# A change to a kernel

A Trainium2 kernel in raw Bass. Each change is traced through the code before it is run; then its result is given, and at the end why.

## The inputs

From the reference program:

~~~python
D_MODEL = 1024
BATCH = 1
SEQ = 256
DEPTH = 1
DEC_BATCH = 8
DEC_SEQ = 1
PAST_LEN = 2048
PAGE_SIZE = 128
RET_HEADS = 8
RET_DV = D_MODEL // RET_HEADS
RET_DK = RET_DV
RET_WIDTH = RET_HEADS * RET_DV
RET_CHUNK = 128
ROPE_BASE = 10000.0
RET_GN_EPS = 1e-5
RWKV_HEAD = 64
RWKV_HEADS = D_MODEL // RWKV_HEAD
RWKV_WIDTH = RWKV_HEADS * RWKV_HEAD
LORA_DECAY = max(32, int(round(D_MODEL ** 0.5 * 1.8 / 32)) * 32)
LORA_A = max(32, int(round(D_MODEL ** 0.5 * 1.8 / 32)) * 32)
LORA_G = max(32, int(round(D_MODEL ** 0.8 * 0.6 / 32)) * 32)
RWKV_GN_EPS = 64e-5
OFF_Q = 0
OFF_K = OFF_Q + RET_HEADS * RET_DK
OFF_V = OFF_K + RET_HEADS * RET_DK
OFF_GSW = OFF_V + RET_WIDTH
OFF_SHIFT = OFF_GSW + RET_WIDTH
N_SHIFT = 3 * RWKV_WIDTH + LORA_DECAY + LORA_A + LORA_G
OFF_GATE_A = OFF_SHIFT + N_SHIFT
OFF_GATE_B = OFF_GATE_A + D_MODEL
N_IN = OFF_GATE_B + D_MODEL
N_GROUPS = 4
EXPERTS_PER_GROUP = 8
N_EXPERTS = N_GROUPS * EXPERTS_PER_GROUP
TOP_K = 2
D_EXPERT = 256
~~~

The reference program's inputs, by name, type and shape:

~~~text
x_prompt: float32 [1, 256, 1024]
x_sample: float32 [8, 1, 1024]
state_ret: float32 [1, 8, 8, 128, 128]
state_rwkv: float32 [1, 8, 16, 64, 64]
state_shift: float32 [1, 8, 1024]
norm_mix: float32 [1, 1024]
w_in: float32 [1, 1024, 9504]
mu_shift: float32 [1, 3360]
ret_gn_w: float32 [1, 1024]
rwkv_w0: float32 [1, 1024]
rwkv_w2: float32 [1, 64, 1024]
rwkv_a0: float32 [1, 1024]
rwkv_a2: float32 [1, 64, 1024]
rwkv_g2: float32 [1, 160, 1024]
rwkv_k_k: float32 [1, 1024]
rwkv_k_a: float32 [1, 1024]
rwkv_r_k: float32 [1, 16, 64]
rwkv_lnx_w: float32 [1, 1024]
rwkv_lnx_b: float32 [1, 1024]
w_out: float32 [1, 1024, 1024]
norm_ffn: float32 [1, 1024]
router_group_w: float32 [1, 1024, 4]
router_group_b: float32 [1, 4]
router_expert_w: float32 [1, 1024, 32]
router_expert_b: float32 [1, 32]
expert_w_gate: float32 [1, 32, 1024, 256]
expert_w_up: float32 [1, 32, 1024, 256]
expert_w_down: float32 [1, 32, 256, 1024]
norm_final: float32 [1024]
~~~

## The kernel

This version passes the check below. Parts that the changes do not touch are left out, as marked.

~~~python
from contextlib import ExitStack
import numpy as np
import concourse.bass as bass
from concourse import mybir
ALU = mybir.AluOpType
ACT = mybir.ActivationFunctionType
F32 = mybir.dt.float32
F32R = mybir.dt.float32r
I32 = mybir.dt.int32
AX_X = mybir.AxisListType.X
P = 128
D = 1024
KT = D // P
TP = 256
TT = TP // P
B = 8
T = TP + B
# ... lines 18 to 20 left out
HD = 64
C = 64
NCH = TP // C
PAST = 2048
NG, EPG = 4, 8
NE = NG * EPG
DE = 256
CAP = 32
QE = 4
# ... lines 30 to 32 left out
RING = 19
STAGES = 3 * NQ
PIECES = QE * STAGES
EARLY = 10
# ... lines 37 to 53 left out
LOGW_C = -0.5 * float(np.exp(-0.5))
# ... lines 55 to 63 left out
    scale = P ** -0.5
# ... lines 65 to 74 left out
        for tt in range(TT):
# ... lines 76 to 144 left out
        self.top = nc.sbuf_top
        self.ring = nc.alloc_sbuf_tensor_at("ring", [P, RING * PIECE], F32, offset=nc.sbuf_top - 4 * RING * PIECE)
    def place(self, j):
        at = RING - 1 - j % RING
# ... lines 149 to 154 left out
def hybrid_moe_step(nc, a, o, k):
    w_in = a["w_in"][0].rearrange("(k p) c -> p k c", p=P)
    with ExitStack() as top:
        keep = {}
        def alloc(ctx, table, name, shape, dt=F32, side=None):
            table[name] = ctx.enter_context(nc.sbuf_tensor(name, shape, dt, side=side))
            return table[name]
        sem = Semaphores(nc)
        banks = top.enter_context(nc.psum_tensor("banks", [P, 8, 512], F32))
        psum = [banks[:, n] for n in range(8)]
        keep["banks"] = banks
        cst = {}
        for n in ("ident", "tri", "ones", "slot"):
            alloc(top, cst, "c_" + n, list(k[n].shape))
        x = alloc(top, keep, "x", [P, 3, D])
        xn = alloc(top, keep, "xn", [P, 3, D])
# ... lines 171 to 176 stand in the diff
        for n, handle in enumerate(early):
            sem.named[f"early{n}"] = handle
        moe_phase(nc, a, o, k, alloc, sem, psum, cst, keep, pieces)
        sem.next_phase()
def mixer_phase(nc, a, o, k, w_in, alloc, sem, psum, cst, keep, pieces, early):
    with ExitStack() as ctx:
        sb = {}
        def buf(name, shape):
            return alloc(ctx, sb, name, shape)
# ... lines 186 to 189 left out
        ident, one64, mean64, mean128 = (cst["c_" + n] for n in ("ident", "one64", "mean64", "mean128"))
        eps = keep["eps"]
        gbc = buf("gbc", [P, D])
        NROW = 5
        merged = buf("merged", [P, KT, T])
        sv, vsm = buf("sv", [P, P // B, B]), buf("vsm", [P, B])
        svt = buf("svt", [NROW * B, P])
        vbc = buf("vbc", [P, NROW, B, HD])
        st, prod = buf("st", [P, B, HD]), buf("prod", [P, B, HD])
        sa = buf("sa", [P, B])
        sy, syc, sysq, syr = (buf(nm, [P, KT, B]) for nm in ("sy", "syc", "sysq", "syr"))
# ... lines 201 to 211 left out
        wall = buf("wall", [P, KT, KT * P])
# ... lines 213 to 215 left out
        pr = xroom[:, 0:16 * C].rearrange("p (u n c) -> p u n c", u=4, n=4)
        la = xroom[:, 16 * C:24 * C].rearrange("p (u n c) -> p u n c", u=4, n=2)
        nroom = keep["xn"][:].rearrange("p t d -> p (t d)")
        at2w, at4w = (nroom[:, n * 8 * C:(n + 1) * 8 * C].rearrange("p (u n c) -> p u n c", u=4, n=2) for n in range(2))
# ... lines 220 to 237 left out
        stat = alloc(pro, sb, "stat", [P, 3, 4])
# ... lines 239 to 241 left out
        mult, add, sub = ALU.mult, ALU.add, ALU.subtract
        def mm(pe, out, lhsT, rhs, start, stop, loose=False):
            return nc.tensor.matmul(out, lhsT, rhs, start=start, stop=stop, skip_group_check=loose)
# ... lines 245 to 378 left out
        ygate, ybias = buf("ygate", [P, TP]), buf("ybias", [P, TP])
        mshift = [front_buf(f"mshift{n}", [P, TX + 1]) for n in range(3)]
        r, kx, vx = front_tok("r"), front_tok("kx"), tok("vx")
        thw, tha, gg = front_tok("thw"), front_tok("tha"), front_tok("gg")
# ... lines 383 to 393 left out
        a2, a4, nt, nn = (buf(nm, [P, 4, C]) for nm in ("a2", "a4", "nt", "nn"))
# ... lines 395 to 400 left out
        ycg, yt = buf("ycg", [P, TP]), buf("yt", [P, TP])
# ... lines 402 to 404 left out
        zst = [buf(f"zst{n}", [P, HD]) for n in range(NCH)]
        zout = buf("zout", [HD, 2, HD])
        ys, yc, ysq, yrs = tok("ys"), tok("yc"), tok("ysq"), tok("yrs")
# ... lines 408 to 413 left out
        os_ = ys
        osq, ors, oc = tok("osq"), tok("ors"), tok("oc")
        pj = [psum[0], psum[1]]
        M = psum[2:8]
# ... lines 418 to 421 left out
        def c4(x):
            return x[:, 0:4 * C].rearrange("p (u c) -> p u c", u=4)
        def beside(b, width, at=0, step=None):
            step = step or width
            return lambda ps, u: banks[ps, 2 + b + u % 2, u // 2 * step + at:u // 2 * step + at + width]
        def heads(b, width):
            return banks[:, 2 + b:4 + b, 0:2 * width].rearrange("p h (t c) -> p t h c", t=TT)
        def by_heads(x):
            return x.rearrange("p (t h) c -> p t h c", h=2)
# ... lines 431 to 442 left out
        def done(eng, name, i):
            eng.wait_ge(sem(name), i + 1)
        def past(eng, name, n):
            eng.wait_ge(sem(name), n)
# ... lines 447 to 476 left out
        def pe_pass(pe, i, n, wst):
            front, back = i is not None, n is not None
            late = back and not (isinstance(n, int) and n == 1)
            def meanwhile(kk_):
                if not front:
                    if kk_ == 0:
                        pe.wait_ge(sem("ga_tanh"), KT)
# ... lines 484 to 491 stand in the diff
                project(pe, i, U_RK, 1)
# ... lines 493 to 495 left out
            if back:
# ... lines 497 to 503 left out
                for t in range(TT):
                    for m, src in ((0, bt), (2, kt)):
                        for par in range(2):
                            at = slice(t * P + par * C, t * P + par * C + C)
# ... lines 508 to 510 left out
                for t in range(TT):
                    for par in range(2):
                        at = slice(t * P + par * C, t * P + par * C + C)
# ... lines 514 to 519 stand in the diff
                project(pe, i, U_R, 0)
                project(pe, i, U_R, 1)
            if back:
# ... lines 523 to 530 left out
                by_chunk(pe, lambda ps, u: c4(M[4])[ps, u, :], lambda ps, u: pr[ps, u, 2, :],
                         lambda ps, u: tmk[ps, u // 2, 2, HALF[u % 2]]).then_inc(sem("inverse_mm"), 1)
            if front:
# ... lines 534 to 557 stand in the diff
                mm(pe, pj[1][:, 0:T], one64[:], kks[:], True, True).then_inc(sem("projected"), 1)
                project(pe, i, U_Q, 0)
            if back:
# ... lines 561 to 563 left out
                by_chunk(pe, lambda ps, u: c4(M[0])[ps, u, :], lambda ps, u: a8i[ps, u, :], lambda ps, u: w2s[ps, u, :]).then_inc(sem("inverse_mm"), 1)
                past(pe, "rhs_ready", n)
                past(pe, "o_sq", n)
                mm(pe, M[4][:, 0:T], mean128[:], osq[:], True, True).then_inc(sem("ovar_mm"), 1)
# ... lines 568 to 574 stand in the diff
# ... lines 575 to 579 left out
                if late:
                    settle(pe)
# ... lines 582 to 588 stand in the diff
# ... lines 589 to 593 left out
# ... lines 594 to 600 stand in the diff
                settle(pe)
# ... lines 602 to 608 stand in the diff
# ... lines 609 to 644 left out
            for c in range(1, NCH):
                if back:
# ... lines 647 to 657 left out
                    for h in range(2):
                        hs = slice(HD * h, HD * h + HD)
# ... lines 660 to 671 stand in the diff
            if front:
# ... lines 673 to 680 left out
                nc.tensor.transpose(M[0][:, 0:P], krx[:].rearrange("p j r -> p (j r)"), ident[:])
# ... lines 682 to 689 stand in the diff
# ... lines 690 to 708 left out
                mm(pe, M[0][:, 0:T], mean128[:], os_[:], True, True).then_inc(sem("omean_mm"), 1)
        wst = {n: front_buf("wst_" + n, [P, P]) for n in ("w", "a", "ga", "gb")}
        def act_pass(act, i, n):
# ... lines 712 to 714 left out
            def y_root(m, bank):
                past(act, "yvar_mm", m)
                A.activation(yrs[:, 0:TP], bank[:, 0:TP], ACT.Sqrt, bias=eps[:, 1:2]).then_inc(sem("y_root"), 1)
# ... lines 718 to 772 left out
            if front:
# ... lines 774 to 779 left out
                A.activation(thg[:], pj[1][:, 0:T], ACT.Tanh, scale=0.5).then_inc(sem("gs_tanh"), 1)
            if back:
                past(act, "y_mm", n)
                for par in range(2):
                    last = A.copy(ys[:, 0:TP].rearrange("p (t a c) -> p t a c", t=TT, a=2)[:, :, par, :],
                                  YB[par][:, 0:TT * C].rearrange("p (t c) -> p t c", t=TT))
# ... lines 786 to 792 stand in the diff
                done(act, "kv8_mm", i)
                A.copy(ks8[:], M[0][:, 0:2 * P].rearrange("p (n c) -> p n c", n=2)).then_inc(sem("ks8_ready"), 1)
            if back:
                past(act, "yc_ready", n)
                A.activation(ysq[:, 0:TP], yc[:, 0:TP], ACT.Square).then_inc(sem("y_sq"), 1)
            if front:
# ... lines 799 to 805 stand in the diff
                A.copy(stp[:], M[4][:, 0:P]).then_inc(sem("stp_ready"), 1)
                done(act, "o_mm", i)
                A.copy(os_[:], M[5][:, 0:T]).then_inc(sem("o_copy"), 1)
                done(act, "svt_mm", i)
                last_pass(act, "scr_sent", 16 * i)
                A.copy(svt[:], M[1][0:NROW * B, 0:P]).then_inc(sem("svt_ready"), 1)
                projected(act, i, U_GB)
# ... lines 813 to 846 stand in the diff
                dve.wait_ge(sem("row_prod"), 2 * n + (at - 2))
# ... lines 848 to 850 left out
            def self_wait(name):
                done(dve, name, i)
# ... lines 853 to 878 left out
            if back:
# ... lines 880 to 885 left out
                for h in range(2):
                    last = V.tensor_tensor(la[:, h::2, :, :], M[2 + h][:, 0:TT * C].rearrange("p (t c) -> p t c", t=TT).unsqueeze(2).broadcast_to([P, TT, 2, C]),
# ... lines 888 to 912 stand in the diff
                V.tensor_tensor(kmod[:], kmod[:], kx[:], mult).then_inc(sem("kmod_ready"), 1)
                self_wait("lp_ready")
                V.tensor_tensor(lpx[:], lp[:], thw[:], sub).then_inc(sem("lpx_ready"), 1)
            if front:
                mix(2, "v", vx, U_RV)
            if back:
                inverse(dve, "a8", n)
                V.tensor_tensor(by_heads(a8i), heads(4, C), eye2, add).then_inc(sem("a8i_ready"), 1)
# ... lines 921 to 924 left out
            if back:
# ... lines 926 to 931 stand in the diff
                dve.wait_ge(sem("kk_step"), i * 3 + 1)
                V.reciprocal(kkn[:], kkn[:]).then_inc(sem("kk_step"), 1)
            if back:
                inverse(dve, "nt", n)
                V.tensor_copy(by_heads(nt[:]), heads(2, C)).then_inc(sem("nt_copy"), 1)
# ... lines 937 to 942 stand in the diff
                inverse(dve, "n2", n)
# ... lines 944 to 949 stand in the diff
# ... lines 950 to 973 left out
            for c in range(NCH):
# ... lines 975 to 979 left out
                if front:
# ... lines 981 to 987 left out
                    elif c == 2:
# ... lines 989 to 1000 stand in the diff
            if front:
# ... lines 1002 to 1005 left out
                V.tensor_tensor(vdiag[:], ks8[:, 1:2, :].broadcast_to([P, 2, P]), pair[:].unsqueeze(2).broadcast_to([P, 2, P]), mult).then_inc(sem("vdiag_ready"), 1)
# ... lines 1007 to 1022 left out
            if back:
# ... lines 1024 to 1038 stand in the diff
                self_wait("gates_ready")
# ... lines 1040 to 1047 stand in the diff
                V.scalar_tensor_tensor(out=ybias[:], in0=bonus[:, 0:TP], scalar=par("lnx_b"), in1=gg[:, 0:TP], op0=add, op1=mult)
                V.tensor_copy(spost[:, 0, bass.ds(i, 1), :].rearrange("p o b -> p (o b)"), bonus[:, TP:T])
                V.tensor_copy(spost[:, 1, bass.ds(i, 1), :].rearrange("p o b -> p (o b)"), gg[:, TP:T]).then_inc(sem("front_end"), 1)
# ... lines 1051 to 1082 left out
            def then(ins):
                count[0] += 1
                ins.then_inc(sem("state_step"), 1)
                pool.wait_ge(sem("state_step"), n * STEPS + (count[0] - STEPS))
# ... lines 1087 to 1107 left out
            pool.sem_inc(sem("rows_free"), 1)
# ... lines 1109 to 1113 left out
        def out_pass(eng, i, n):
# ... lines 1115 to 1120 left out
            if i is not None:
                settle(eng)
                done(eng, "stp_ready", i)
                eng.dma_start(o["ret_p"][0, 0][bass.ds(i, 1)].rearrange("o k v -> (o k) v"), stp[:]).then_inc(sem("stp_sent"), 16)
                settle(eng)
                done(eng, "snew_ready", i)
# ... lines 1127 to 1144 stand in the diff
                if s < KT:
                    projected(sp, KT - 1, use)
                    sp.dma_start(wall[:, s, :], wo[:, s, :]).then_inc(sem("wout_in"), 16)
            spread_rows(sp, KT)
            early_pieces(sp)
            sp.wait_ge(sem("y_mm"), KT)
            sp.dma_start(keep["x"][:, 0:2, :], a["x_prompt"][0].rearrange("(t p) d -> p t d", p=P)).then_inc(sem("x2_in"), 16)
            sp.dma_start(keep["x"][0:B, 2, :], a["x_sample"].rearrange("b t d -> (b t) d")).then_inc(sem("x2_in"), 16)
            sp.dma_start(gbc[:], a["norm_ffn"].partition_broadcast(P)).then_inc(sem("x2_in"), 16)
            sp.wait_ge(sem("x2_in"), 48)
        def early_pieces(sp):
# ... lines 1156 to 1158 left out
            sp.wait_ge(sem("stp_sent"), 16 * KT)
# ... lines 1160 to 1194 stand in the diff
            def then(ins):
# ... lines 1196 to 1211 stand in the diff
            def chan(m):
                return parc[:, PX[m], :].unsqueeze(2).broadcast_to([P, KT, B])
            then(V.tensor_tensor(syc[:], syc[:], chan("lnx_w"), mult))
            then(V.tensor_tensor(syc[:], syc[:], chan("lnx_b"), add))
# ... lines 1216 to 1228 stand in the diff
                sp_pass(sp, 0)
# ... lines 1230 to 1233 left out
            def _(pool):
# ... lines 1235 to 1243 left out
                pool.sem_inc(sem("rows_free"), 1)
                state_in(pool, 0)
                out_pass(pool, 0, None)
                with pool.Fori(1, KT) as i:
                    state_pass(pool, i)
# ... lines 1249 to 1254 stand in the diff
            @block.scalar
# ... lines 1256 to 1280 left out
def moe_phase(nc, a, o, k, alloc, sem, psum, cst, keep, pieces):
    mult, add, sub = ALU.mult, ALU.add, ALU.subtract
    SIZE = [P, P, B]
    with ExitStack() as ctx:
        sb = {}
        def buf(name, shape, dt=F32):
            return alloc(ctx, sb, name, shape, dt)
        ident, tri, ones, slot = (cst["c_" + n] for n in ("ident", "tri", "ones", "slot"))
        x, xn, stat, eps = keep["x"], keep["xn"], keep["xstat"], keep["eps"]
        alloc(ctx, sb, "ring_room", [P, RING * PIECE], side="right")
        place = pieces.place
# ... lines 1292 to 1310 stand in the diff
        gmask = buf("gmask", [P, 3, NG])
        gexp, gsum = buf("gexp", [P, 3, NG]), buf("gsum", [P, 3, 4])
# ... lines 1313 to 1325 left out
        def rows(tt):
# ... lines 1327 to 1337 left out
        with nc.Block() as block:
            def half_in(sp, j, src, hf, name):
                hc = slice(hf * 512, (hf + 1) * 512)
                sp.dma_start(place(j).rearrange("p (k f) -> p k f", f=D)[:, :, hc],
                             src.rearrange("(p k) f -> p k f", p=P)[:, :, hc]).then_inc(sem(name), 16)
            def load_round(sp, rnd):
# ... lines 1344 to 1355 left out
                for j in range(LAST, PIECES):
# ... lines 1357 to 1367 stand in the diff
                with sp.If(n_rounds > 1):
# ... lines 1369 to 1371 left out
                sp.dma_start(gfin, a["norm_final"].rearrange("(o d) -> o d", o=1).partition_broadcast(P)).then_inc(sem("gfin_in"), 16)
# ... lines 1373 to 1382 left out
                return n_rounds
# ... lines 1384 to 1393 stand in the diff
                mm = nc.tensor.matmul
                for kk in range(KT):
                    for tt in range(2):
                        at = (kk % 2) * TP + tt * P
# ... lines 1398 to 1409 stand in the diff
                        pe.wait_ge(sem("xnt_samples"), 1)
# ... lines 1411 to 1503 left out
                def last_scatter(n, hf):
                    pe.wait_ge(sem("scat_add"), 6 * n + AHEAD["scat_add"])
                    pe.wait_ge(sem(f"y_copy{hf}"), n + (1 + AHEAD[f"y_copy{hf}"]))
                    for tt in ORDER:
                        mm(end_bank(tt, hf)[rows(tt), :], SW[(NQ - 1) % 2][:, cols(tt)], ysb[:, hf * 512:(hf + 1) * 512], start=True, stop=True).then_inc(sem("scat_mm"), 1)
                loop(pe, one_round)
# ... lines 1510 to 1519 stand in the diff
                act.wait_ge(sem("gdiff_ready"), 1)
# ... lines 1521 to 1563 left out
            def _(dve):
                V = nc.vector
                step = [0]
                def then(ins):
# ... lines 1568 to 1577 stand in the diff
                V.memset(pos[:], 0.0)
                V.memset(lg[:], 0.0)
                V.tensor_scalar(slotm[:], slot[:, 0:CAP], -NOT_HERE, None, add)
                V.memset(gpad[:], -3.0e38)
# ... lines 1582 to 1594 stand in the diff
                for tt in range(3):
                    last = V.tensor_tensor(lg[rows(tt), tt, :], psum[0][rows(tt), tt * 64:tt * 64 + NG + NE], rb[rows(tt), :], add)
# ... lines 1597 to 1729 left out
~~~

## The check

Each version is built for the chip and then run in the instruction-level simulator with its race detector on. The run must end, and the outputs must be finite and agree with the reference within bounds. A version can fail by a data race, a semaphore race, a deadlock, NaN or inf, wrong values, a read of memory that it has not written, or a refusal by the build. The simulator fills memory that was never written with NaN and refuses most reads of bytes that still belong to an earlier tile.

## Change 1, to the kernel above

~~~diff
--- before.py
+++ after.py
@@ -171,6 +171,8 @@
         stat = alloc(top, keep, "xstat", [P, 3, 4])
         eps = alloc(top, keep, "eps", [P, 4])
         pieces = Pieces(nc, a)
+        alloc(top, keep, "rw", [P, KT, NG + NE])
+        alloc(top, keep, "rb", [P, NG + NE])
         early = [top.enter_context(nc.semaphore(f"early{n}")) for n in range(-(-EARLY // QE))]
         mixer_phase(nc, a, o, k, w_in, alloc, sem, psum, cst, keep, pieces, early)
         sem.next_phase()
@@ -484,8 +486,12 @@
                         pe.wait_ge(sem("gb_tanh"), KT)
                         pe.wait_ge(sem("wout_in"), 16 * KT)
                         pe.wait_ge(sem("prompt_merged"), KT - 2)
-                    if kk_ < KT - 2:
-                        w_out_part(pe, 0, [kk_])
+                    if kk_ == KT - 2:
+                        pe.wait_ge(sem("prompt_merged"), KT - 1)
+                    w_out_part(pe, 0, [kk_])
+            def second_tile(kk_):
+                if not front:
+                    w_out_part(pe, 1, [kk_])
             if front:
                 project(pe, i, U_RK, 0)
             if front:
@@ -514,6 +520,7 @@
                         for h, hs in enumerate(HALF):
                             last = mm(pe, M[2 + h][HALF[par], t * C:(t + 1) * C], ar[hs, t, 0, par * C:par * C + C], bt[hs, at], True, True)
                 last.then_inc(sem("prod"), 1)
+                meanwhile(0)
             if front:
                 bank_free(pe, i, U_A)
                 mm(pe, pj[0][:, 0:T], wst["a"][:], lwa[:], True, True).then_inc(sem("projected"), 1)
@@ -534,24 +541,21 @@
                 project(pe, i, U_RV, 0)
             if back:
                 settle(pe)
-                past(pe, "a2_copy", n)
-                past(pe, "w0_ready", n)
                 past(pe, "at2_copy", n)
                 past(pe, "a2i_ready", n)
                 by_chunk(pe, beside(2, C, 0, P), lambda ps, u: a2[ps, u, :], lambda ps, u: at2w[ps, u, 0, :], 0, 1).then_inc(sem("inverse_mm"), 1)
                 by_chunk(pe, beside(0, C), lambda ps, u: at2w[ps, u, 0, :], lambda ps, u: a2[ps, u, :], 0, 1).then_inc(sem("inverse_mm"), 1)
                 by_chunk(pe, beside(2, C, C, P), lambda ps, u: a2i[ps, u, :], lambda ps, u: at2w[ps, u, 1, :], 0, 1).then_inc(sem("inverse_mm"), 1)
-                meanwhile(0)
+                meanwhile(1)
             if front:
                 project(pe, i, U_RV, 1)
             if back:
                 settle(pe)
                 past(pe, "at4_copy", n)
-                past(pe, "a4_copy", n)
                 past(pe, "a4i_ready", n)
                 by_chunk(pe, beside(4, C), lambda ps, u: at4w[ps, u, 0, :], lambda ps, u: a4[ps, u, :], 1, 0).then_inc(sem("inverse_mm"), 1)
                 by_chunk(pe, beside(2, C), lambda ps, u: a4i[ps, u, :], lambda ps, u: at4w[ps, u, 1, :], 1, 0).then_inc(sem("inverse_mm"), 1)
-                meanwhile(1)
+                meanwhile(2)
             if front:
                 bank_free(pe, i, U_KK)
                 done(pe, "kk_sq", i)
@@ -568,7 +572,7 @@
                 if late:
                     past(pe, "y_sq", n - 1)
                     mm(pe, M[5][:, 0:TP], mean64[:], ysq[:, 0:TP], True, True).then_inc(sem("yvar_mm"), 1)
-                meanwhile(2)
+                meanwhile(3)
             if front:
                 project(pe, i, U_Q, 1)
             if back:
@@ -582,7 +586,7 @@
                     past(pe, "y_root", n - 1)
                 by_chunk(pe, beside(4, P), lambda ps, u: w3[ps, u, :],
                          lambda ps, u: rhs[ps, u].rearrange("p a b -> p (a b)"), 0, 1).then_inc(sem("inverse_mm"), 1)
-                meanwhile(3)
+                meanwhile(4)
             if front:
                 project(pe, i, U_K, 0)
             if back:
@@ -594,7 +598,7 @@
                 past(pe, "nti_ready", n)
                 past(pe, "x0_copy", n)
                 by_chunk(pe, beside(2, P), lambda ps, u: nti[ps, u, :], lambda ps, u: x0[ps, u, :], 1, 0).then_inc(sem("inverse_mm"), 1)
-                meanwhile(4)
+                meanwhile(5)
             if front:
                 project(pe, i, U_K, 1)
             if back:
@@ -602,7 +606,7 @@
                 past(pe, "n2i_ready", n)
                 past(pe, "y1_copy", n)
                 by_chunk(pe, lambda ps, u: v4(M[1])[ps, u, :], lambda ps, u: n2i[ps, u, :], lambda ps, u: y1[ps, u, :]).then_inc(sem("inverse_mm"), 1)
-                meanwhile(5)
+                meanwhile(6)
             if front:
                 bank_free(pe, i, U_G)
                 mm(pe, pj[0][:, 0:T], wst["ga"][:], lga[:], True, False)
@@ -660,12 +664,17 @@
                         last = mm(pe, YB[par][hs, t * C:(t + 1) * C], zst[c - 1][hs, :], q[hs, c * C:(c + 1) * C], False, True, True)
                     if c == NCH - 1:
                         last.then_inc(sem("y_mm"), 1)
+                    second_tile(c - 1)
                 if front:
                     project(pe, i, U_GS if c < 3 else U_GA, (c - 1) % 2)
             if back:
                 settle(pe)
                 past(pe, f"state{NCH - 1}", n)
-                nc.tensor.transpose(M[0][0:HD, 0:P], zst[NCH - 1][:], ident[:]).then_inc(sem("zt_mm"), 1)
+                nc.tensor.transpose(M[0 if front else 5][0:HD, 0:P], zst[NCH - 1][:], ident[:]).then_inc(sem("zt_mm"), 1)
+                if not front:
+                    pe.wait_ge(sem("rows_free"), KT + 1)
+                    mm(pe, M[4][:, 0:KT * B], mean64[:], sy[:].rearrange("p k b -> p (k b)"), True, True).then_inc(sem("symean"), 1)
+                    second_tile(NCH - 1)
                 past(pe, "y_copy", n)
                 mm(pe, M[1][:, 0:TP], mean64[:], ys[:, 0:TP], True, True).then_inc(sem("ymean_mm"), 1)
                 past(pe, "zt_copy", n)
@@ -682,8 +691,12 @@
                 nc.tensor.transpose(M[0][:, P:2 * P], vrx[:].rearrange("p j r -> p (j r)"), ident[:]).then_inc(sem("kv8_mm"), 1)
                 project(pe, i, U_GA, 1)
             if not front:
+                second_tile(NCH)
+                pe.wait_ge(sem("sysq_ready"), 1)
+                mm(pe, M[4][:, KT * B:2 * KT * B], mean64[:], sysq[:].rearrange("p k b -> p (k b)"), True, True).then_inc(sem("syvar"), 1)
+                past(pe, "zt_copy", n)
                 past(pe, "y_sq", n)
-                mm(pe, M[2][:, 0:TP], mean64[:], ysq[:, 0:TP], True, True).then_inc(sem("yvar_mm"), 1)
+                mm(pe, M[5][:, 0:TP], mean64[:], ysq[:, 0:TP], True, True).then_inc(sem("yvar_mm"), 1)
             if front:
                 done(pe, "sc_ready", i)
                 done(pe, "kvt_copy", i)
@@ -786,7 +799,10 @@
                 last.then_inc(sem("y_copy"), 1)
                 past(act, "zt_mm", n)
                 act.wait_ge(sem("zout_free"), n)
-                A.copy(zout[:], M[0][0:HD, 0:P].rearrange("p (h c) -> p h c", h=2)).then_inc(sem("zt_copy"), 1)
+                A.copy(zout[:], M[0 if front else 5][0:HD, 0:P].rearrange("p (h c) -> p h c", h=2)).then_inc(sem("zt_copy"), 1)
+            if not front:
+                act.wait_ge(sem("syc_ready"), 1)
+                A.activation(sysq[:], syc[:], ACT.Square).then_inc(sem("sysq_ready"), 1)
             if front:
                 done(act, "kvt_mm", i)
                 A.copy(kvt[:], v4(M[3])).then_inc(sem("kvt_copy"), 1)
@@ -799,7 +815,9 @@
                 projected(act, i, U_GA)
                 A.activation(ga[:], pj[0][:, 0:T], ACT.Tanh, scale=0.5).then_inc(sem("ga_tanh"), 1)
             if not front:
-                y_root(n, M[2])
+                act.wait_ge(sem("syvar"), 1)
+                A.activation(syr[:].rearrange("p k b -> p (k b)"), M[4][:, KT * B:2 * KT * B], ACT.Sqrt, bias=eps[:, 1:2]).then_inc(sem("syroot"), 1)
+                y_root(n, M[5])
             if front:
                 done(act, "stp_mm", i)
                 last_pass(act, "stp_sent", i * 16)
@@ -813,34 +831,34 @@
                 A.activation(gb[:], pj[1][:, 0:T], ACT.Tanh, scale=0.5).then_inc(sem("gb_tanh"), 1)
                 done(act, "oc_ready", i)
                 A.activation(osq[:], oc[:], ACT.Square).then_inc(sem("o_sq"), 1)
+        def prompt_tile(m):
+            return merged[:, bass.ds(m - 1, 1), 0:TP].rearrange("p o t -> p (o t)")
+        def y_inverse(dve, m):
+            past(dve, "y_root", m)
+            nc.vector.reciprocal(yrs[:, 0:TP], yrs[:, 0:TP]).then_inc(sem("y_step"), 1)
+        def y_merge(dve, m):
+            dve.wait_ge(sem("y_step"), m * 2 - 1)
+            nc.vector.tensor_tensor(yt[:], ycg[:], yrs[:, 0:TP], mult).then_inc(sem("y_step"), 1)
+            dve.wait_ge(sem("y_step"), m * 2)
+            nc.vector.tensor_tensor(prompt_tile(m), prompt_tile(m), yt[:], add).then_inc(sem("prompt_merged"), 1)
         def dve_pass(dve, i, n):
             V = nc.vector
             front, back = i is not None, n is not None
             late = back and not (isinstance(n, int) and n == 1)
-            def prompt_tile(m):
-                return merged[:, bass.ds(m - 1, 1), 0:TP].rearrange("p o t -> p (o t)")
             def norm_part(c):
                 if c == 0:
                     past(dve, "o_root", n)
-                    V.reciprocal(ors[:], ors[:]).then_inc(sem("o_inv"), 1)
+                    V.reciprocal(ors[:], ors[:]).then_inc(sem("o_step"), 1)
                 elif c == 1:
-                    past(dve, "o_inv", n)
-                    V.tensor_tensor(oc[:], oc[:], ors[:], mult).then_inc(sem("on"), 1)
-                    past(dve, "on", n)
+                    dve.wait_ge(sem("o_step"), n * 2 - 1)
+                    V.tensor_tensor(oc[:], oc[:], ors[:], mult).then_inc(sem("o_step"), 1)
+                    dve.wait_ge(sem("o_step"), n * 2)
                     V.tensor_tensor(prompt_tile(n), oc[:, 0:TP], sg[:, 0:TP], mult)
                     V.tensor_tensor(spost[:, 2, bass.ds(n - 1, 1), :].rearrange("p o b -> p (o b)"), oc[:, TP:T], sg[:, TP:T], mult).then_inc(sem("ret_out"), 1)
                 elif late and c == 2:
-                    y_inverse(n - 1)
+                    y_inverse(dve, n - 1)
                 elif late:
-                    y_merge(n - 1)
-            def y_inverse(m):
-                past(dve, "y_root", m)
-                V.reciprocal(yrs[:, 0:TP], yrs[:, 0:TP]).then_inc(sem("y_inv"), 1)
-            def y_merge(m):
-                past(dve, "y_inv", m)
-                V.tensor_tensor(yt[:], ycg[:], yrs[:, 0:TP], mult).then_inc(sem("y_step"), 1)
-                past(dve, "y_step", m)
-                V.tensor_tensor(prompt_tile(m), prompt_tile(m), yt[:], add).then_inc(sem("prompt_merged"), 1)
+                    y_merge(dve, n - 1)
             c2 = "p (t c) -> p t c"
             def row_sum(at):
                 out = sa[:] if at == 1 else sy[:, bass.ds(n - 1, 1), :].rearrange("p o b -> p (o b)")
@@ -888,25 +906,24 @@
                                            mlo[:].unsqueeze(1).broadcast_to([P, TT, 2, C]), mult)
                 last.then_inc(sem("l_masked"), 1)
                 past(dve, "masked", n)
-                V.tensor_tensor(at2w[:, :, 1, :], pr[:, :, 0, :], cst["c_id64"][:].unsqueeze(1).broadcast_to([P, 4, C]), add).then_inc(sem("w0_ready"), 1)
+                V.tensor_tensor(at2w[:, :, 1, :], pr[:, :, 0, :], cst["c_id64"][:].unsqueeze(1).broadcast_to([P, 4, C]), add)
             if front:
                 done(dve, "w_tanh", i)
-                V.tensor_scalar(thw[:], thw[:], LOGW_C, LOGW_C, mult, add).then_inc(sem("lw_ready"), 1)
+                V.tensor_scalar(thw[:], thw[:], LOGW_C, LOGW_C, mult, add)
                 done(dve, "a_tanh", i)
                 V.tensor_scalar(tha[:], tha[:], 0.5, 0.5, mult, add).then_inc(sem("a_ready"), 1)
             if back:
                 inverse(dve, "a2", n)
-                V.tensor_copy(a2[:], c4(M[0])).then_inc(sem("a2_copy"), 1)
+                V.tensor_copy(a2[:], c4(M[0]))
                 V.tensor_tensor(a2i[:], c4(M[0]), eye, add).then_inc(sem("a2i_ready"), 1)
             if front:
                 mix(0, "r", r, U_R)
-                self_wait("lw_ready")
+                self_wait("a_ready")
                 V.tensor_tensor_scan(lp[:], scanm[:], thw[:], 0.0, mult, add).then_inc(sem("lp_ready"), 1)
-                self_wait("a_ready")
                 V.tensor_scalar(kmod[:], tha[:], par("k_a"), par("om_ka"), mult, add).then_inc(sem("km_part"), 1)
             if back:
                 inverse(dve, "a4", n)
-                V.tensor_copy(by_heads(a4[:]), heads(0, C)).then_inc(sem("a4_copy"), 1)
+                V.tensor_copy(by_heads(a4[:]), heads(0, C))
                 V.tensor_tensor(by_heads(a4i), heads(0, C), eye2, add).then_inc(sem("a4i_ready"), 1)
             if front:
                 self_wait("km_part")
@@ -926,6 +943,8 @@
                 inverse(dve, "w3", n)
                 V.tensor_copy(w3, c4(M[0])).then_inc(sem("w3_ready"), 1)
                 row_sum(1)
+                if not front:
+                    norm_part(0)
             if front:
                 done(dve, "kk_root", i)
                 V.tensor_scalar(kkn[:], kkn[:], 1e-12, None, ALU.max).then_inc(sem("kk_step"), 1)
@@ -937,6 +956,8 @@
                 V.tensor_tensor(by_heads(nti[:]), heads(2, C), eye2, add).then_inc(sem("nti_ready"), 1)
                 inverse(dve, "x0", n)
                 V.tensor_copy(by_heads(x0[:]), heads(4, P)).then_inc(sem("x0_copy"), 1)
+                if not front:
+                    norm_part(2)
             if front:
                 rotary("q", U_Q, (0, 1), qr)
             if back:
@@ -944,6 +965,9 @@
                 V.tensor_tensor(by_heads(n2i[:]), heads(0, C), eye2, add).then_inc(sem("n2i_ready"), 1)
                 inverse(dve, "y1", n)
                 V.tensor_copy(by_heads(y1), heads(2, P)).then_inc(sem("y1_copy"), 1)
+                if not front:
+                    norm_part(1)
+                    norm_part(3)
             if front:
                 self_wait("q_rope")
                 rotary("k", U_K, (2, 3), kr)
@@ -989,12 +1013,15 @@
                         V.tensor_tensor(bt[:], ba[:, 0:TP], en[:, 0:TP], mult)
                     else:
                         V.tensor_tensor(kt[:], kmod[:, 0:TP], en[:, 0:TP], mult).then_inc(sem("abkr_ready"), 1)
-                if back:
+                if back and front:
                     norm_part(c)
             if front:
                 done(dve, "sc_mm", i)
                 dve.wait_ge(sem("rdec_in"), 16 * (i + 1))
                 V.tensor_tensor(sc[:], M[4][:, 0:TP + P], rdec[:], mult).then_inc(sem("sc_ready"), 1)
+            if not front:
+                dve.wait_ge(sem("symean"), 1)
+                V.tensor_tensor(syc[:].rearrange("p k b -> p (k b)"), sy[:].rearrange("p k b -> p (k b)"), M[4][:, 0:KT * B], sub).then_inc(sem("syc_ready"), 1)
             if back:
                 past(dve, "ymean_mm", n)
                 V.tensor_tensor(yc[:, 0:TP], ys[:, 0:TP], M[1][:, 0:TP], sub).then_inc(sem("yc_ready"), 1)
@@ -1024,15 +1051,13 @@
                 past(dve, "yc_ready", n)
                 V.tensor_tensor(ycg[:], yc[:, 0:TP], ygate[:], mult).then_inc(sem("ycg_ready"), 1)
                 past(dve, "ret_out", n)
-                V.tensor_tensor(prompt_tile(n), prompt_tile(n), ybias[:], add).then_inc(sem("bias_in"), 1)
-            if not front:
-                past(dve, "ycg_ready", n)
-                y_inverse(n)
-                y_merge(n)
+                V.tensor_tensor(prompt_tile(n), prompt_tile(n), ybias[:], add)
             if front:
                 if back:
                     past(dve, f"state{NCH - 1}", n)
                 V.tensor_copy(epc[:], ep[:, C - 1:TP:C])
+                done(dve, "omean_mm", i)
+                V.tensor_tensor(oc[:], os_[:], M[0][:, 0:T], sub).then_inc(sem("oc_ready"), 1)
                 done(dve, "gb_tanh", i)
                 V.tensor_scalar(ga[:], ga[:], 0.25, 0.25, mult, add)
                 V.tensor_scalar(gb[:], gb[:], 0.5, 0.5, mult, add).then_inc(sem("gates_ready"), 1)
@@ -1040,8 +1065,6 @@
                 self_wait("gs_silu")
                 V.scalar_tensor_tensor(out=sg[:], in0=sg[:], scalar=par("gn_w"), in1=ga[:], op0=mult, op1=mult)
                 V.tensor_tensor(gg[:], gg[:], gb[:], mult).then_inc(sem("rgate_ready"), 1)
-                done(dve, "omean_mm", i)
-                V.tensor_tensor(oc[:], os_[:], M[0][:, 0:T], sub).then_inc(sem("oc_ready"), 1)
                 self_wait("rgate_ready")
                 self_wait("bonus_sum")
                 V.tensor_scalar(ygate[:], gg[:, 0:TP], par("lnx_w"), None, mult)
@@ -1127,18 +1150,21 @@
                 eng.dma_start(o["ret_s"][0].rearrange("b h k v -> k h b v")[:, bass.ds(i, 1), :, :].rearrange("k o b v -> k (o b) v"), snew).then_inc(sem("snew_sent"), 16)
         scr_rows = nc.dram_tensor("scr_rows", [2, NROW, B, HD], F32, kind="Internal").ap()
         SIZE = [P, P, B]
+        junk, scaled = (vbc[:, n:n + 2].rearrange("p m b k -> p (m b k)") for n in (0, 2))
+        OUT = ((psum[0], psum[1]), (M[2], M[0]))
         def w_out_part(pe, tt, kks):
             rows = slice(0, SIZE[tt])
             for kk_ in kks:
                 for hf in range(2):
-                    last = mm(pe, psum[2 * tt + hf][rows, :], merged[:, kk_, tt * P:tt * P + SIZE[tt]], wall[:, kk_, hf * 512:(hf + 1) * 512],
+                    last = mm(pe, OUT[tt][hf][rows, :], merged[:, kk_, tt * P:tt * P + SIZE[tt]], wall[:, kk_, hf * 512:(hf + 1) * 512],
                               kk_ == 0, kk_ == KT - 1, True)
             return last
         def w_out_samples(pe):
             for kk_ in range(KT):
                 for c in range(4):
-                    mm(pe, psum[4][c * 32:c * 32 + B, 0:D // 4], merged[:, kk_, TP:T], wall[:, kk_, c * (D // 4):(c + 1) * (D // 4)],
-                       kk_ == 0, kk_ == KT - 1, True)
+                    last = mm(pe, M[3][c * 32:c * 32 + B, 0:D // 4], merged[:, kk_, TP:T], wall[:, kk_, c * (D // 4):(c + 1) * (D // 4)],
+                              kk_ == 0, kk_ == KT - 1, True)
+            last.then_inc(sem("so_mm"), 1)
         def sp_tail(sp):
             wo = a["w_out"][0].rearrange("(k p) c -> p k c", p=P)
             for use, s in slot_of.items():
@@ -1160,35 +1186,34 @@
             sp.wait_ge(sem("snew_sent"), 16 * KT)
             for j in range(EARLY):
                 pieces.load(sp, j).then_inc(early[j // QE], 16)
+            rw, rb = keep["rw"], keep["rb"]
+            sp.dma_start(rw[:, :, 0:NG], a["router_group_w"][0].rearrange("(p k) c -> p k c", p=P)).then_inc(early[-1], 16)
+            sp.dma_start(rw[:, :, NG:NG + NE], a["router_expert_w"][0].rearrange("(p k) c -> p k c", p=P)).then_inc(early[-1], 16)
+            sp.dma_start(rb[:, 0:NG], a["router_group_b"].partition_broadcast(P)).then_inc(early[-1], 16)
+            sp.dma_start(rb[:, NG:NG + NE], a["router_expert_b"].partition_broadcast(P)).then_inc(early[-1], 16)
         def pe_tail(pe):
-            past(pe, "yc_ready", KT)
-            w_out_part(pe, 1, range(KT - 2))
-            pe.wait_ge(sem("prompt_merged"), KT - 1)
-            for tt in range(TT):
-                w_out_part(pe, tt, [KT - 2])
+            w_out_part(pe, 1, [KT - 3])
+            w_out_part(pe, 1, [KT - 2])
+            past(pe, "zt_copy", KT)
+            pe.wait_ge(sem("merged_all"), 1)
+            w_out_samples(pe)
             pe.wait_ge(sem("prompt_merged"), KT)
             w_out_part(pe, 0, [KT - 1]).then_inc(sem("wo_mm"), 1)
             w_out_part(pe, 1, [KT - 1]).then_inc(sem("wo_mm"), 1)
-            pe.wait_ge(sem("rows_free"), KT + 1)
-            mm(pe, psum[7][:, 0:KT * B], mean64[:], sy[:].rearrange("p k b -> p (k b)"), True, True).then_inc(sem("symean"), 1)
-            pe.wait_ge(sem("sysq_ready"), 1)
-            mm(pe, psum[6][:, 0:KT * B], mean64[:], sysq[:].rearrange("p k b -> p (k b)"), True, True).then_inc(sem("syvar"), 1)
-            pe.wait_ge(sem("merged_all"), 1)
-            w_out_samples(pe)
         def act_tail(act):
-            act.wait_ge(sem("syc_ready"), 1)
-            nc.scalar.activation(sysq[:], syc[:], ACT.Square).then_inc(sem("sysq_ready"), 1)
-            act.wait_ge(sem("syvar"), 1)
-            nc.scalar.activation(syr[:].rearrange("p k b -> p (k b)"), psum[6][:, 0:KT * B], ACT.Sqrt, bias=eps[:, 1:2]).then_inc(sem("syroot"), 1)
+            A, stat = nc.scalar, keep["xstat"]
             act.wait_ge(sem("wout_in"), 16 * KT)
             act.wait_ge(sem("projected"), KT * USES)
-            for tt in range(TT):
-                act.wait_ge(sem("x1_ready"), tt + 1)
-                if tt:
-                    act.wait_ge(sem("x1_sq"), tt)
-                nc.scalar.activation(keep["xn"][:, 2, :], keep["x"][:, tt, :], ACT.Square, accum_out=keep["xstat"][:, tt, 0:1]).then_inc(sem("x1_sq"), 1)
-            act.wait_ge(sem("x1_sq"), TT)
-            nc.scalar.activation(keep["xstat"][:, 0:TT, 1:2], keep["xstat"][:, 0:TT, 0:1], ACT.Sqrt, scale=1.0 / D, bias=eps[:, 2:3]).then_inc(sem("x1_root"), 1)
+            act.wait_ge(sem("rows_free"), KT + 1)
+            for at, tt in enumerate((2, 0, 1)):
+                m = slice(0, SIZE[tt])
+                act.wait_ge(sem("x1_ready"), at + 1)
+                A.activation(junk[m, :], keep["x"][m, tt, :], ACT.Square, accum_out=stat[m, tt, 0:1]).then_inc(sem("x1_sq"), 1)
+                act.wait_ge(sem("x1_sq"), at + 1)
+                A.activation(stat[m, tt, 1:2], stat[m, tt, 0:1], ACT.Sqrt, scale=1.0 / D, bias=eps[m, 2:3]).then_inc(sem("x1_root"), 1)
+                if tt == 2:
+                    act.wait_ge(sem("x1_inv"), 1)
+                    A.activation(scaled[m, :], keep["x"][m, tt, :], ACT.Copy, scale=stat[m, tt, 2:3]).then_inc(sem("xs_scaled"), 1)
         def dve_tail(dve):
             V = nc.vector
             step = [0]
@@ -1196,16 +1221,6 @@
                 step[0] += 1
                 ins.then_inc(sem("tail_step"), 1)
                 dve.wait_ge(sem("tail_step"), step[0])
-            V.memset(keep["xstat"][:], 1.0)
-            dve.wait_ge(sem("x2_in"), 48)
-            for tt in range(TT):
-                dve.wait_ge(sem("wo_mm"), tt + 1)
-                for hf in range(2):
-                    hc = slice(hf * 512, (hf + 1) * 512)
-                    last = V.tensor_tensor(keep["x"][:, tt, hc], keep["x"][:, tt, hc], psum[2 * tt + hf][:], add)
-                last.then_inc(sem("x1_ready"), 1)
-            dve.wait_ge(sem("symean"), 1)
-            V.tensor_tensor(syc[:].rearrange("p k b -> p (k b)"), sy[:].rearrange("p k b -> p (k b)"), psum[7][:, 0:KT * B], sub).then_inc(sem("syc_ready"), 1)
             dve.wait_ge(sem("syroot"), 1)
             then(V.reciprocal(syr[:], syr[:]))
             then(V.tensor_tensor(syc[:], syc[:], syr[:], mult))
@@ -1216,13 +1231,42 @@
             then(V.tensor_tensor(syc[:], syc[:], spost[:, 0], add))
             then(V.tensor_tensor(syc[:], syc[:], spost[:, 1], mult))
             V.tensor_tensor(merged[:, :, TP:T], syc[:], spost[:, 2], add).then_inc(sem("merged_all"), 1)
-            stat = keep["xstat"]
-            dve.wait_ge(sem("x1_root"), 1)
-            then(V.reciprocal(stat[:, 0:TT, 2:3], stat[:, 0:TT, 1:2]))
+            past(dve, "ycg_ready", KT)
+            y_inverse(dve, KT)
+            y_merge(dve, KT)
+            x, xn, stat = keep["x"], keep["xn"], keep["xstat"]
+            then(V.memset(stat[:], 1.0))
+            dve.wait_ge(sem("x2_in"), 48)
+            dve.wait_ge(sem("so_mm"), 1)
+            for c in range(4):
+                cc = slice(c * (D // 4), (c + 1) * (D // 4))
+                last = V.tensor_tensor(x[0:B, 2, cc], x[0:B, 2, cc], M[3][c * 32:c * 32 + B, 0:D // 4], add)
+            last.then_inc(sem("x1_ready"), 1)
+            def inverse_root(at, tt):
+                dve.wait_ge(sem("x1_root"), at + 1)
+                V.reciprocal(stat[0:SIZE[tt], tt, 2:3], stat[0:SIZE[tt], tt, 1:2]).then_inc(sem("x1_inv"), 1)
             for tt in range(TT):
-                V.scalar_tensor_tensor(out=keep["xn"][:, tt, :].rearrange("p (k c) -> p c k", k=KT),
-                                       in0=keep["x"][:, tt, :].rearrange("p (c k) -> p c k", k=KT), scalar=stat[:, tt, 2:3],
+                dve.wait_ge(sem("wo_mm"), tt + 1)
+                for hf in range(2):
+                    hc = slice(hf * 512, (hf + 1) * 512)
+                    last = V.tensor_tensor(x[:, tt, hc], x[:, tt, hc], OUT[tt][hf][:], add)
+                last.then_inc(sem("x1_ready"), 1)
+                if tt == 0:
+                    inverse_root(0, 2)
+            for tt in range(TT):
+                inverse_root(tt + 1, tt)
+                dve.wait_ge(sem("x1_inv"), tt + 2)
+                V.scalar_tensor_tensor(out=xn[:, tt, :].rearrange("p (k c) -> p c k", k=KT),
+                                       in0=x[:, tt, :].rearrange("p (c k) -> p c k", k=KT), scalar=stat[:, tt, 2:3],
                                        in1=gbc[:].rearrange("p (c k) -> p c k", k=KT), op0=mult, op1=mult)
+        def pool_tail(pool):
+            past(pool, "y_mm", KT)
+            nc.gpsimd.memset(keep["xn"][:, 2, :], 0.0).then_inc(sem("xn2_zero"), 1)
+            pool.wait_ge(sem("x2_in"), 48)
+            pool.wait_ge(sem("xn2_zero"), 1)
+            pool.wait_ge(sem("xs_scaled"), 1)
+            nc.gpsimd.tensor_tensor(keep["xn"][0:B, 2, :].rearrange("p (k c) -> p c k", k=KT),
+                                    scaled[0:B, :].rearrange("p (c k) -> p c k", k=KT), gbc[0:B, :].rearrange("p (c k) -> p c k", k=KT), mult)
         with nc.Block() as block:
             @block.sync
             def _(sp):
@@ -1249,6 +1293,7 @@
                     out_pass(pool, i, i)
                 state_pass(pool, KT)
                 out_pass(pool, None, KT)
+                pool_tail(pool)
                 for nm in ("stp_sent", "snew_sent"):
                     pool.wait_ge(sem(nm), 16 * KT)
                 pool.wait_ge(sem("zout_free"), KT + 1)
@@ -1292,19 +1337,16 @@
         FIRST_LATE = RING - 2
         late = pieces.ring[:, 0:2 * PIECE]
         xnt = late[:, 0:KT * T].rearrange("p (k t) -> p k t", k=KT)
-        gffn = late[:, KT * T:KT * T + D]
         assert all(j % RING != 1 for j in range(PIECES - 3 * QE, PIECES))
         gfin, junk_end = place(1)[:, 0:D], place(1)[:, D:2 * D]
         ysb = buf("ysb", [P, D])
-        junk = ysb
         xg = [buf(f"xg{n}", [P, KT, P]) for n in range(2)]
         G = [buf(f"G{n}", [P, 3, QE, CAP]) for n in range(2)]
         Gw = [buf(f"Gw{n}", [P, 3, QE, CAP]) for n in range(2)]
         SW = [buf(f"SW{n}", [P, T]) for n in range(2)]
         th = buf("th", [P, DE])
         hT = buf("hT", [P, DE // P, P])
-        rw = buf("rw", [P, KT, NG + NE])
-        rb = buf("rb", [P, NG + NE])
+        rw, rb = keep["rw"], keep["rb"]
         lg = buf("lg", [P, 3, NG + NE])
         gpad = buf("gpad", [P, 3, 8])
         top, topi, topf = buf("topv", [P, 3, 8]), buf("topi", [P, 3, 8], mybir.dt.uint32), buf("topf", [P, 3, 8])
@@ -1357,11 +1399,6 @@
                     half_in(sp, j, a["expert_w_down"][0, NE - QE + j - LAST], 1, "last_in")
             @block.sync
             def _(sp):
-                sp.dma_start(gffn[0:B, :], a["norm_ffn"].partition_broadcast(B)).then_inc(sem("gffn_in"), 16)
-                sp.dma_start(rw[:, :, 0:NG], a["router_group_w"][0].rearrange("(p k) c -> p k c", p=P)).then_inc(sem("rw_in"), 16)
-                sp.dma_start(rw[:, :, NG:NG + NE], a["router_expert_w"][0].rearrange("(p k) c -> p k c", p=P)).then_inc(sem("rw_in"), 16)
-                sp.dma_start(rb[:, 0:NG], a["router_group_b"].partition_broadcast(P)).then_inc(sem("rw_in"), 16)
-                sp.dma_start(rb[:, NG:NG + NE], a["router_expert_b"].partition_broadcast(P)).then_inc(sem("rw_in"), 16)
                 load_round(sp, 0)
                 sp.wait_ge(sem("rounds_ready"), 1)
                 n_rounds = sp.value_load(rounds_i[0:1, 0:1], min_val=1, max_val=MAX_ROUNDS)
@@ -1384,10 +1421,9 @@
             AHEAD = {"hx_done": 1, "scat_add": 6, "y_copy0": 1, "y_copy1": 1, "hT_copy": 2, "scat_mm": 7, "ht_mm": 1, "xg_copy": 1, "xg_mm": 2, "swt_mm": 2}
             @block.gpsimd
             def _(pool):
-                nc.gpsimd.memset(xn[:, 2, :], 0.0).then_inc(sem("xn2_zero"), 1)
                 for j in range(EARLY):
                     if j % QE == 0:
-                        pool.wait_ge(sem(f"early{j // QE}"), 16 * min(QE, EARLY - j))
+                        pool.wait_ge(sem(f"early{j // QE}"), 16 * (QE if EARLY - j > QE else EARLY - j + 4))
                     pool.sem_inc(sem(f"piece_in{j}"), 16)
             @block.tensor
             def _(pe):
@@ -1398,12 +1434,11 @@
                         last = nc.tensor.transpose(psum[kk // 2][:, at:at + P], xn[:, tt, kk * P:(kk + 1) * P], ident[:])
                     if kk % 2:
                         last.then_inc(sem("xnt_mm"), 1)
-                pe.wait_ge(sem("rw_in"), 64)
+                pe.wait_ge(sem(f"early{(EARLY - 1) // QE}"), 16 * ((EARLY - 1) % QE + 1 + 4))
                 for tt in range(3):
                     if tt == 0:
                         pe.wait_ge(sem("xnt_copy"), KT // 2)
                     if tt == 2:
-                        pe.wait_ge(sem("xn2_ready"), 1)
                         for kk in range(KT):
                             last = nc.tensor.transpose(psum[6][:, kk * B:(kk + 1) * B], xn[0:B, 2, kk * P:(kk + 1) * P], ident[0:B, 0:B])
                         last.then_inc(sem("xnt_samples_mm"), 1)
@@ -1510,10 +1545,6 @@
             @block.scalar
             def _(act):
                 A = nc.scalar
-                act.wait_ge(sem("x1_ready"), 1)
-                A.activation(junk[0:B, :], x[0:B, 2, :], ACT.Square, accum_out=stat[0:B, 2, 0:1]).then_inc(sem("x1_sq"), 1)
-                act.wait_ge(sem("x1_sq"), 1)
-                A.activation(stat[0:B, 2, 1:2], stat[0:B, 2, 0:1], ACT.Sqrt, scale=1.0 / D, bias=eps[0:B, 2:3]).then_inc(sem("x1_root"), 1)
                 for b in (2, 3):
                     act.wait_ge(sem("xnt_mm"), b + 1)
                     A.copy(xnt[:, 2 * b:2 * b + 2, 0:TP], psum[b][:].rearrange("p (k t) -> p k t", k=2)).then_inc(sem("xnt_copy"), 1)
@@ -1568,10 +1599,6 @@
                     step[0] += 1
                     ins.then_inc(sem("router_step"), 1)
                     dve.wait_ge(sem("router_step"), step[0])
-                for c in range(4):
-                    cc = slice(c * (D // 4), (c + 1) * (D // 4))
-                    last = V.tensor_tensor(x[0:B, 2, cc], x[0:B, 2, cc], psum[4][c * 32:c * 32 + B, 0:D // 4], add)
-                last.then_inc(sem("x1_ready"), 1)
                 for name, value in AHEAD.items():
                     dve.sem_inc(sem(name), value)
                 V.memset(gmask[:], 0.0)
@@ -1582,13 +1609,6 @@
                 for b in (0, 1):
                     dve.wait_ge(sem("xnt_mm"), b + 1)
                     V.tensor_copy(xnt[:, 2 * b:2 * b + 2, 0:TP], psum[b][:].rearrange("p (k t) -> p k t", k=2)).then_inc(sem("xnt_copy"), 1)
-                dve.wait_ge(sem("x1_root"), 1)
-                then(V.reciprocal(stat[0:B, 2, 2:3], stat[0:B, 2, 1:2]))
-                dve.wait_ge(sem("gffn_in"), 16)
-                dve.wait_ge(sem("xn2_zero"), 1)
-                V.scalar_tensor_tensor(out=xn[0:B, 2, :].rearrange("p (k c) -> p c k", k=KT),
-                                       in0=x[0:B, 2, :].rearrange("p (c k) -> p c k", k=KT), scalar=stat[0:B, 2, 2:3],
-                                       in1=gffn[0:B, :].rearrange("p (c k) -> p c k", k=KT), op0=mult, op1=mult).then_inc(sem("xn2_ready"), 1)
                 dve.wait_ge(sem("xnt_samples_mm"), 1)
                 V.tensor_copy(xnt[:, :, TP:T], psum[6][:, 0:KT * B].rearrange("p (k b) -> p k b", k=KT)).then_inc(sem("xnt_samples"), 1)
                 dve.wait_ge(sem("logit_mm"), 1)
~~~

### Trace

1. The hunks in order.
- `rw`, `rb` move from the MoE phase into `top`.
- PE: `meanwhile` now runs k = 0..6 on banks 0 and 1. `second_tile` feeds `OUT[1] = (M[2], M[0])`, banks 4 and 2.
- PE drops its waits on `a2_copy`, `w0_ready`, `a4_copy`.
- On the last pass `zt` goes to M[5], `symean`/`syvar` go to M[4], and `yvar` moves from M[2] to M[5].
- ACT: `zt_copy` reads M[5]; `sysq` and `syroot` move into the pass.
- DVE: `o_step`/`y_step` replace four semaphores, `norm_part` moves on the last pass, `bias_in` and `lw_ready` go, `syc` moves, `oc_ready` moves earlier.
- Tails: samples go to M[3] (bank 5). `junk` and `scaled` lie in `vbc`. A `pool_tail` appears. Four router loads join `early[-1]`.
- MoE: the sample norm block and `gffn`, `rw_in`, `xn2_ready`, `x1_*` go.

2. Is every k of both output tiles multiplied exactly once? Tile 0: `meanwhile(0)` to `meanwhile(6)` give k = 0..6, and `pe_tail` gives 7. Tile 1: `second_tile(c - 1)` for c = 1, 2, 3 gives 0, 1, 2; then `second_tile(NCH - 1)` gives 3, `second_tile(NCH)` gives 4, and the tail gives 5, 6, 7. Start is at k = 0, stop at k = 7, in order. The count closes.

3. Is `merged` ready for each? At k = 0 PE waits `prompt_merged` KT-2 = 6, covering k = 0..5. At k = 6 it waits 7, and at 7 the tail waits 8. `prompt_merged` 7 comes from `norm_part(3)`, which DVE issues right after `y1_copy`. PE passes `y1_copy` before `meanwhile(6)`, so DVE does not need that step of PE. `norm_part(0)` needs `o_root`, whose `ovar_mm` PE issues earlier. `norm_part(2)` needs `y_root` 7, and PE itself waits on that before the x0 product. No cycle in the printed lines; the ACT lines between are left out.

4. Step counts. `o_step`: pass n adds two, so after the reciprocal it is 2n-1 and after the product 2n; the waits match at n = 1 (1, 2) and n = 8 (15, 16). `y_step` for m: 2m-1, then 2m; m = 1 is made in pass 2, m = 8 in `dve_tail`. Order 0, 2, 1, 3 on the last pass mixes no counter.

5. Do removed waits leave a hole? `a2` is written just before `a2i`, whose increment comes from a later DVE instruction; the Trainium skill states that the VectorE queue is strict FIFO, and that a next op does not start until the pipe empties. PE's wait on `a2i_ready` therefore covers `a2` and `at2w[..,1,..]`; `a4i_ready` covers `a4`. `thw` is written before `tha`, so `a_ready` covers the scan. `bias_in`: `y_merge` waits on `y_step` from a reciprocal issued after the bias add.

6. Banks on the last pass. Before `second_tile(0)`, PE has waited `n2i_ready` (banks 2, 3 read) and `y1_copy` (banks 4, 5 read), so these earlier reads of M[0] and M[2] are done. M[5] takes `zt` after `state3`; the x0 product in banks 6, 7 was read before `x0_copy`, which PE waited on. M[4] takes `symean` in columns 0..63 after `rows_free`. `syvar` goes to columns 64..127 after `sysq_ready`, which follows `syc_ready`, so DVE has finished reading that bank. `yvar` enters M[5] after `zt_copy`. Samples enter M[3] after `zt_copy` KT, hence after ACT's `y_copy`. The definition of `YB` and the banks of the state products are left out; the waits agree with `YB` on M[1] and M[3].

7. Could the new chain lock? PE: `zt_mm`, wait `rows_free` 9, `symean`, then `y_copy`, `ymean_mm`, then `sysq_ready`, `syvar`, `y_sq`, `yvar`. ACT: `y_copy`, `zt_copy`, `syc_ready`, `sysq`, `y_sq`, `syvar`, `syroot`, `y_root`. DVE: `symean`, `syc`, `ymean_mm`, `yc`, and in the tail `syroot`, `merged_all`, `y_root`, `prompt_merged`. Each wait has its producer earlier in these lists. Pool must reach `rows_free` 9 without a DVE step that comes after `symean`; the second `row_sum` is in lines left out, so that point stays open without evidence against it. `rows_free` counts one initial plus eight passes = 9, as the old tail expected.

8. Tail statistics. `stat` is set to 1.0 under `then`, before DVE's first `x1_ready`. ACT order is 2, 0, 1 with `x1_ready` 1, 2, 3. DVE adds samples (1), tile 0 (2), then `inverse_root(0, 2)` gives `x1_inv` 1, which ACT awaits before `scaled`; then tile 1 (3). `inverse_root(1, 0)` needs `x1_root` 2, `inverse_root(2, 1)` needs 3; waits `x1_inv` 2 and 3 match. ACT does not need tile 1 to make `x1_inv` 1, so no cycle.

9. `vbc` is [P, 5, 8, 64]; slots 0..1 and 2..3 are 1024 floats each, disjoint. ACT enters after `rows_free` 9. Repeated `junk` writes are separated by `x1_sq`. `scaled` is read by Pool after `xs_scaled`. The per-partition scale on a Copy activation fits the Trainium skill: an ACTIVATE takes scale as a [128,1] operand, and Copy is a listed function.

10. `pool_tail`: the memset of `xn[:, 2]` follows `y_mm` 8; `at2w`, `at4w` lie in the first 1024 floats, tile 0. The product waits `x2_in` 48 (gbc), `xn2_zero` and `xs_scaled`. All operands are SBUF, as GpSimd requires. `dve_tail` writes only tiles 0 and 1. MoE starts after the block.

11. Early semaphores: ceil(10/4) = 3. `early[2]` receives pieces 8, 9 and four router loads: 96. Pool at j = 0, 4 waits 64; at j = 8 it waits 16*(2+4) = 96. PE waits 16*(1+1+4) = 96. No partial wait on the shared count. DVE's read of `rb` follows `logit_mm`, hence PE's wait.

12. Does the growth of 1152 + 144 bytes per partition in the mixer push a live buffer under the early pieces? The mixer's total is not formable from the printed lines; the growth is small. `ycg`, `yrs`, `yt` are now used a little later, but the early loads already ran before SP's `y_mm` wait, so those buffers had to lie clear of them.

13. `oc_ready` moves ahead of `gb_tanh`; `omean_mm` needs `o_copy`, which ACT issues before its `gb` work, so DVE is not held in a ring.

14. No printed line yields a fault. The riskiest new access is the M[2]/M[0] accumulation during the chunk loop; next is the `symean` wait moved into DVE's pass. The forecast is that the version passes, with some weight left on a race or hang in unprinted lines.

Verdict before the run: it passes the check (chance of passing: 75 in 100).

### Result

The version passed the check. It also gave the right result on a Trainium2 chip.

## Why change 1 passed

A near version failed with a data race:

~~~text
RaceCondition: Single-core race (core 0)
WRITE(vbc) without proper synchronization with prior op WRITE(vbc) which is Activation instruction #363, but this WRITE is only synchronized with Activation instructions through #362.
Prior Instruction I-937 : ACT Activation wait:S[x1_inv]>=1 out=[dt.float32@vbc_set:[[2560, 8], [1, 1024]]] in=[dt.float32@x_set+2048:[[3072, 8], [1, 1024]], 0, dt.float32@xstat_set+10:[[12, 8], [1, 1]], 0] func=ActivationFunctionType.Copy  update:S[xs_scaled]++1
[cut]
~~~

From that version to this one:

~~~diff
--- before.py
+++ after.py
@@ -1151,5 +1151,5 @@
         scr_rows = nc.dram_tensor("scr_rows", [2, NROW, B, HD], F32, kind="Internal").ap()
         SIZE = [P, P, B]
-        junk = vbc[:, 0:2].rearrange("p m b k -> p (m b k)")
+        junk, scaled = (vbc[:, n:n + 2].rearrange("p m b k -> p (m b k)") for n in (0, 2))
         OUT = ((psum[0], psum[1]), (M[2], M[0]))
         def w_out_part(pe, tt, kks):
@@ -1209,5 +1209,4 @@
                 m = slice(0, SIZE[tt])
                 act.wait_ge(sem("x1_ready"), at + 1)
-                act.wait_ge(sem("x1_free"), at)
                 A.activation(junk[m, :], keep["x"][m, tt, :], ACT.Square, accum_out=stat[m, tt, 0:1]).then_inc(sem("x1_sq"), 1)
                 act.wait_ge(sem("x1_sq"), at + 1)
@@ -1215,6 +1214,5 @@
                 if tt == 2:
                     act.wait_ge(sem("x1_inv"), 1)
-                    A.activation(junk[m, :], keep["x"][m, tt, :], ACT.Copy, scale=stat[m, tt, 2:3]).then_inc(sem("xs_scaled"), 1)
-                    act.sem_inc(sem("x1_free"), 2)
+                    A.activation(scaled[m, :], keep["x"][m, tt, :], ACT.Copy, scale=stat[m, tt, 2:3]).then_inc(sem("xs_scaled"), 1)
         def dve_tail(dve):
             V = nc.vector
@@ -1269,5 +1267,5 @@
             pool.wait_ge(sem("xs_scaled"), 1)
             nc.gpsimd.tensor_tensor(keep["xn"][0:B, 2, :].rearrange("p (k c) -> p c k", k=KT),
-                                    junk[0:B, :].rearrange("p (c k) -> p c k", k=KT), gbc[0:B, :].rearrange("p (c k) -> p c k", k=KT), mult)
+                                    scaled[0:B, :].rearrange("p (c k) -> p c k", k=KT), gbc[0:B, :].rearrange("p (c k) -> p c k", k=KT), mult)
         with nc.Block() as block:
             @block.sync
~~~

The easiest place to break was ACT's reuse of `vbc`. ACT squares three tiles into `junk`, and between the first and second it writes the scaled samples that Pool reads.

In the near version that Copy also wrote `junk`, guarded by `act.sem_inc(sem("x1_free"), 2)` and `act.wait_ge(sem("x1_free"), at)`. The message names the Copy (I-937, Activation #363, `update:S[xs_scaled]++1`) as the earlier write, with the new write synchronized only through #362. The new write is likely the tile 0 Square, since the message cuts its line. The increment was not attached to the Copy. The Trainium skill's PSUM page says the sequencer waits only for prior instructions to be dispatched, not to complete, so an increment there is no completion signal. The message decides the case the same way.

That Square would also have had nothing ordering it after Pool's read of `junk`; the message does not report that pair.

Here `for n in (0, 2)` puts `junk` in slots 0 and 1 and `scaled` in slots 2 and 3, each 2 * 8 * 64 = 1024 floats. Squares into `junk` are ordered by `act.wait_ge(sem("x1_sq"), at + 1)`, and Pool reads `scaled` after `xs_scaled`. Nothing shown writes `scaled` again.

The trace in hindsight. Step 9 decided it: `junk` and `scaled` are disjoint, `x1_sq` separates the squares, and `xs_scaled` precedes Pool's read. Step 14 ranked the M[2]/M[0] accumulation as riskiest instead.

Step 3 is false in "which DVE issues right after `y1_copy`": `norm_part(1)` comes between. Its conclusion stands.

Step 5 cites the FIFO and the emptying pipe but not the skill's qualification that a next op that is not held starts earlier, nor its warning that the DRAIN is not a data-visibility fence. The readers there still wait on a semaphore from a later DVE instruction.

The recounted sums hold: 96 on `early[2]`, `rows_free` 9, and 1152 and 144 bytes.

Steps 3, 6, 7 and 12 leaned on left-out lines (ACT, `YB`, Pool against `row_sum`, the space total). The pass settles those doubts for the simulator; the chip gave the right result.

To carry over. When one engine reuses a scratch buffer that another engine reads, check that each overwrite is ordered after the completion of the earlier access, as by a wait on an increment attached to it, and not only by a separate `sem_inc` with no wait on that access and no drain before it, or that the two uses have disjoint bytes.
